# A change to a kernel

A Trainium2 kernel in Tile for eight cores. Each change is traced through the code before it is run; then its result is given, and at the end why.

## The inputs

From the reference program:

~~~python
D_MODEL = 1024
BATCH = 1
SEQ = 2048
DEPTH = 1
N_MEM = 256
GRID_W = 64
HEAD_DIM = 128
D_MIX = 2 * D_MODEL
A_WIDTH = D_MIX // 2
A_HEADS = A_WIDTH // HEAD_DIM
A_KV_HEADS = A_HEADS // 4
A_GROUP = A_HEADS // A_KV_HEADS
A_KV_WIDTH = A_KV_HEADS * HEAD_DIM
Q_BLOCK = 128
ROPE_AXIS_DIM = HEAD_DIM // 2
ROPE_THETA = 10000.0
B_WIDTH = D_MIX // 4
B_HEADS = B_WIDTH // HEAD_DIM
B_QKV_WIDTH = 3 * B_WIDTH
N_DIR = 2
CONV_K = 5
CHUNK = 64
M_WIDTH = D_MIX // 4
M_HEADS = M_WIDTH // HEAD_DIM
IN_WIDTHS = (A_WIDTH, A_KV_WIDTH, A_KV_WIDTH, B_QKV_WIDTH, N_DIR * B_HEADS, N_DIR * B_HEADS, M_WIDTH, D_MIX)
IN_WIDTH = A_WIDTH + 2 * A_KV_WIDTH + B_QKV_WIDTH + 2 * N_DIR * B_HEADS + M_WIDTH + D_MIX
EPS = 1e-6
kernel_name = "hybrid_parallel_axialgqa_gdeltanet_memxattn"
_drawn_inputs = setup_float32
def setup_float32(seed: int = 0) -> dict:
    key = jax.random.key(0)
    ks = jax.random.split(key, 16)
    f32 = jnp.float32
    nrm = lambda k, shp: jax.random.normal(k, shp, f32)
    dt = jnp.exp(jax.random.uniform(ks[8], (DEPTH, N_DIR, B_HEADS), f32, np.log(1e-3), np.log(1e-1)))
    return {
        "x": nrm(ks[0], (BATCH, SEQ, D_MODEL)),
        "mem": nrm(ks[1], (BATCH, N_MEM, D_MODEL)),
        "norm_pre_w": 1.0 + 0.02 * nrm(ks[2], (DEPTH, D_MODEL)),
        "w_in": nrm(ks[3], (DEPTH, D_MODEL, IN_WIDTH)) * D_MODEL ** -0.5,
        "q_norm_w": 1.0 + 0.02 * nrm(ks[4], (DEPTH, HEAD_DIM)),
        "k_norm_w": 1.0 + 0.02 * nrm(ks[5], (DEPTH, HEAD_DIM)),
        "conv_w": nrm(ks[6], (DEPTH, CONV_K, B_QKV_WIDTH)) * CONV_K ** -0.5,
        "a_log": jnp.log(jax.random.uniform(ks[7], (DEPTH, N_DIR, B_HEADS), f32, 1.0, 16.0)),
        "dt_bias": dt + jnp.log(-jnp.expm1(-dt)),
        "delta_norm_w": 1.0 + 0.02 * nrm(ks[9], (DEPTH, HEAD_DIM)),
        "mem_norm_w": 1.0 + 0.02 * nrm(ks[10], (DEPTH, D_MODEL)),
        "w_mem_kv": nrm(ks[11], (DEPTH, D_MODEL, 2 * M_WIDTH)) * D_MODEL ** -0.5,
        "w_out": nrm(ks[12], (DEPTH, D_MIX, D_MODEL)) * D_MIX ** -0.5,
        "norm_post_w": 1.0 + 0.02 * nrm(ks[13], (DEPTH, D_MODEL)),
    }
def setup_float32(seed=0):
    import zlib
    import numpy as np
    out = dict(_drawn_inputs(seed))
    spreads = {}
    factors = {'q_norm_w': 8.0,
     'k_norm_w': 8.0,
     'delta_norm_w': 3.708,
     'mem_norm_w': 8.0,
     'norm_post_w': 3.878}
    for name, (base, spread) in spreads.items():
        noise = np.random.default_rng([zlib.crc32(name.encode()), seed]).standard_normal(out[name].shape)
        drawn = base * np.exp(spread * noise) if base else spread * noise
        out[name] = __import__('jax').numpy.asarray(drawn.astype(out[name].dtype))
    for name, factor in factors.items():
        out[name] = (out[name] * factor).astype(out[name].dtype)
    return out
def setup_inputs():
    return {k: jnp.asarray(v).astype(jnp.bfloat16) for k, v in setup_float32(0).items()}
~~~

## The kernel

This version passes the check below.

~~~python
import math
import ml_dtypes
import numpy as np
import concourse.bass as bass
from concourse import mybir
BF = mybir.dt.bfloat16
F32 = mybir.dt.float32
U16 = mybir.dt.uint16
ACT = mybir.ActivationFunctionType
ALU = mybir.AluOpType
AX = mybir.AxisListType
PSUM = bass.MemoryType.PSUM
GROUP = [list(range(8))]
S = 2048
D = 1024
TOK = 256
NT = 16
EPS = 1e-6
ALL = ("core_a", "core_b", "hbm")
C_MNEG, C_ID, C_BD, C_M5, C_M5T, C_M6T, C_INC = (128 * i for i in range(7))
C_IST = 896
C_MST = 928
C_ROT = 1088
C_SEL = 1216
C_D = 1232
C_W = 1234
def input_shard_spec():
    return {
        "x": (None, ALL, None),
        "w_mem_kv": (None, None, ALL),
        "a_log": (None, "hbm", ("core_a", "core_b")),
        "dt_bias": (None, "hbm", ("core_a", "core_b")),
    }
def _dir_table():
    tab = np.zeros((2, 128, C_W), np.float32)
    r = np.arange(128)
    for d in range(2):
        t = tab[d]
        row, col = r[:, None], r[None, :]
        before = (row < col) if d == 0 else (row > col)
        upto = before | (row == col)
        t[:, C_MNEG : C_MNEG + 128] = np.where(upto, 0.0, -30000.0)
        t[:, C_ID : C_ID + 128] = np.eye(128)
        t[:, C_BD : C_BD + 128] = (row // 32) == (col // 32)
        after = (row > col) if d == 0 else (row < col)
        def lev(l):
            return after & ((row >> l) != (col >> l)) & ((row >> (l + 1)) == (col >> (l + 1)))
        t[:, C_M5 : C_M5 + 128] = lev(5)
        t[:, C_M5T : C_M5T + 128] = lev(5).T
        t[:, C_M6T : C_M6T + 128] = lev(6).T
        t[:, C_INC : C_INC + 128] = upto
        for p in range(128):
            t[p, C_IST + p % 32] = 1.0
        for l in range(5):
            m = lev(l)[:32, :32]
            t[:, C_MST + 32 * l : C_MST + 32 * (l + 1)] = np.tile(m, (4, 1))
        for i in range(128):
            q = (i % 64) // 32
            if q == 0:
                t[i + 32, C_ROT + i] = -1.0
            else:
                t[i - 32, C_ROT + i] = 1.0
        for p in range(64):
            t[p, C_SEL + p // 4] = 1.0
        t[:, C_D] = d
        t[:, C_D + 1] = 1 - d
    return tab.reshape(256, C_W).astype(ml_dtypes.bfloat16)
def _rope_table():
    inv = 10000.0 ** (-np.arange(0, 64, 2, dtype=np.float64) / 64)
    tok = np.arange(S)
    ang = np.zeros((128, S))
    for d in range(128):
        pos = tok // 64 if d < 64 else tok % 64
        ang[d] = pos * inv[d % 32]
    out = np.zeros((8, 128, 2, TOK), np.float32)
    for c in range(8):
        a = ang[:, c * TOK : (c + 1) * TOK]
        out[c, :, 0] = np.cos(a)
        out[c, :, 1] = np.sin(a)
    return out.reshape(1024, 2 * TOK)
def kernel(tc, ins, outs):
    nc = tc.nc
    out = outs[0]
    pe, ve, sc, gp, sy = nc.tensor, nc.vector, nc.scalar, nc.gpsimd, nc.sync
    lowp = nc.allow_low_precision(reason="bf16 operands, fp32 accumulation")
    lowp.__enter__()
    x, mem, w_in = ins["x"], ins["mem"], ins["w_in"]
    dirt = nc.inline_tensor(_dir_table(), name="dirtab")
    ropet = nc.inline_tensor(_rope_table(), name="ropetab")
    pid_s = sy.partition_id()
    dir_a = sc.partition_id() % 2
    import contextlib
    es = contextlib.ExitStack()
    P = es.enter_context(tc.tile_pool(name="main", bufs=1))
    W = es.enter_context(tc.tile_pool(name="wts", bufs=5))
    T2 = es.enter_context(tc.tile_pool(name="tmp2", bufs=2))
    T1 = es.enter_context(tc.tile_pool(name="tmp1", bufs=1))
    PS = es.enter_context(tc.tile_pool(name="ps", bufs=2, space=PSUM))
    PT1 = es.enter_context(tc.tile_pool(name="pt1", bufs=1, space=PSUM))
    pd_open = tc.tile_pool(name="pd", bufs=2, space=PSUM)
    PD = pd_open.__enter__()
    def behind(inst, others):
        for o in others:
            tc.add_manual_dep(
                inst.ins, o.ins.name, mybir.DependencyInfo(mybir.DependencyClass.NoSync, mybir.DependencyReason.DATA), reason="activation table order"
            )
        return inst
    early_ln, silus, late_ln, sends, mids, soft = [], [], [], [], [], []
    def acc(name="s"):
        return PS.tile([128, 1024], F32, name=name, tag="s")
    def after(inst, other):
        tc.add_manual_dep(inst.ins, other.ins.name, mybir.DependencyInfo(mybir.DependencyClass.Sync, mybir.DependencyReason.DATA), reason="load behind exchange")
    def wload(col, tick=None):
        t = W.tile([128, 8, 512], BF, name="w", tag="w")
        ld = sy.dma_start(out=t[:], in_=w_in[0].rearrange("(k p) c -> p k c", p=128)[:, :, col : col + 512])
        if tick is not None:
            after(ld, tick)
        return t
    sc.preload_act_table_set("natural_log_exp_and_others")
    xt = P.tile([128, 2, D], BF, name="xt", tag="xt4")
    for t in range(2):
        sy.dma_start(out=xt[:, t, :], in_=x[0, t * 128 : (t + 1) * 128, :])
    cb = P.tile([128, C_W], BF, name="cb")
    sy.dma_start(out=cb[:], in_=dirt[bass.ds((pid_s % 2) * 128, 128), :])
    vec = P.tile([128, 64], BF, name="vec")
    V_PRE, V_MEM, V_Q, V_K, V_DN, V_AL, V_DT, V_CW = 0, 8, 16, 17, 18, 19, 20, 24
    sc.dma_start(out=vec[:, V_PRE : V_PRE + 8], in_=ins["norm_pre_w"][0].rearrange("(k p) -> p k", p=128))
    wab = P.tile([128, 8, 16], BF, name="wab")
    sc.dma_start(out=wab[:], in_=w_in[0].rearrange("(k p) c -> p k c", p=128)[:, :, 3072:3088])
    wq_b = wload(1536)
    sy.dma_start(out=vec[:, V_MEM : V_MEM + 8], in_=ins["mem_norm_w"][0].rearrange("(k p) -> p k", p=128))
    for nm, c in (("q_norm_w", V_Q), ("k_norm_w", V_K), ("delta_norm_w", V_DN)):
        sy.dma_start(out=vec[:, c : c + 1], in_=ins[nm][0].rearrange("(p o) -> p o", o=1))
    sy.dma_start(out=vec[:, V_AL : V_AL + 1], in_=ins["a_log"][0].to_broadcast([128, 1]))
    sy.dma_start(out=vec[:, V_DT : V_DT + 1], in_=ins["dt_bias"][0].to_broadcast([128, 1]))
    wk_b = wload(2048)
    wv_b = wload(2560)
    memt = P.tile([128, 2, D], BF, name="memt", tag="m4")
    sy.dma_start(out=memt[:], in_=mem[0].rearrange("(t p) d -> p t d", p=128))
    wm = P.tile([128, 8, 128], BF, name="wm", tag="w2")
    sy.dma_start(out=wm[:], in_=ins["w_mem_kv"][0].rearrange("(k p) c -> p k c", p=128))
    cwv = ins["conv_w"][0].rearrange("t (s c) -> s c t", s=3)
    for s in range(3):
        sy.dma_start(
            out=vec[:, V_CW + 5 * s : V_CW + 5 * (s + 1)],
            in_=cwv[s, bass.ds((pid_s // 2) * 128, 128), :],
        )
    rope = P.tile([128, 2, TOK], F32, name="rope", tag="r2")
    sy.dma_start(out=rope[:], in_=ropet[bass.ds(pid_s * 128, 128), :].rearrange("p (a b) -> p a b", a=2))
    w_kv = wload(1024)
    w_z = []
    vf = P.tile([128, 64], F32, name="vf")
    ident = cb[:, C_ID : C_ID + 128]
    ones_bf = P.tile([128, 128], BF, name="ones_bf")
    ve.memset(ones_bf[:], 1.0)
    ones_f = P.tile([128, 128], F32, name="ones_f")
    gp.memset(ones_f[:], 1.0)
    dflag = P.tile([128, 2], F32, name="dflag")
    incf = P.tile([128, 128], F32, name="incf")
    epst = P.tile([128, 1], F32, name="epst")
    gp.memset(epst[:], EPS)
    qkvp = P.tile([128, 3, S + 4], BF, name="qkvp", tag="q12")
    ve.memset(qkvp[:, :, 0:2], 0.0)
    ve.memset(qkvp[:, :, S + 2 : S + 4], 0.0)
    with tc.manual_schedule(engines={mybir.EngineType.PE}):
        def norm_transpose(src, vcol, name):
            junk = T1.tile([128, D], BF, name="junk", tag="junk")
            ss = P.tile([128, 2], F32, name=name + "ss")
            for t in range(2):
                sc.activation(junk[:], src[:, t, :], ACT.Square, accum_out=ss[:, t : t + 1])
            rs = P.tile([128, 2], F32, name=name + "rs")
            sc.activation(rs[:], ss[:], ACT.Ln, scale=1.0 / D, bias=epst[:])
            early_ln.append(sc.activation(rs[:], rs[:], ACT.Exp, scale=-0.5))
            xs = P.tile([128, 2, D], BF, name=name + "xs", tag="xs4")
            for t in range(2):
                ve.tensor_scalar(out=xs[:, t, :], in0=src[:, t, :], scalar1=rs[:, t : t + 1], scalar2=None, op0=ALU.mult)
            ht = P.tile([128, 8, TOK], BF, name=name + "ht", tag="h4" if name == "x" else "mh4")
            for b in range(2):
                tr = PD.tile([128, 4, TOK], BF, name="trx", tag="d")
                for j in range(4):
                    for t in range(2):
                        k = b * 4 + j
                        pe.transpose(tr[:, j, t * 128 : (t + 1) * 128], xs[:, t, k * 128 : (k + 1) * 128], ident)
                for j in range(4):
                    k = b * 4 + j
                    if b == 0:
                        ve.tensor_scalar(out=ht[:, k, :], in0=tr[:, j, :], scalar1=vf[:, vcol + k : vcol + k + 1], scalar2=None, op0=ALU.mult)
                    else:
                        sc.activation(ht[:, k, :], tr[:, j, :], ACT.Copy, scale=vf[:, vcol + k : vcol + k + 1])
            return ht
        ve.tensor_copy(out=vf[:, 0:8], in_=vec[:, 0:8])
        hT = norm_transpose(xt, V_PRE, "x")
        def proj_T(ps, w, wc, start_col):
            for k in range(8):
                mm = pe.matmul(ps[:, start_col : start_col + TOK], lhsT=w[:, k, wc : wc + 128], rhs=hT[:, k, :], start=(k == 0), stop=(k == 7))
            return mm
        send1 = P.tile([128, 8, 768], BF, name="send1", tag="s12")
        sendab = P.tile([128, 8, 4], F32, name="sendab")
        pab = PD.tile([128, 32], F32, name="pab", tag="d")
        for t in range(2):
            for k in range(8):
                pe.matmul(pab[:, t * 16 : t * 16 + 16], lhsT=hT[:, k, t * 128 : (t + 1) * 128], rhs=wab[:, k, :], start=(k == 0), stop=(k == 7))
        for t in range(2):
            for ab in range(2):
                ve.tensor_copy(
                    out=sendab[:, :, t * 2 + ab].rearrange("p (h d) -> p h d", d=2),
                    in_=pab[:, t * 16 + ab * 8 : t * 16 + ab * 8 + 8].rearrange("p (d h) -> p h d", d=2),
                )
        abr = P.tile([128, 8, 4], F32, name="abr")
        with tc.collective(replica_groups=GROUP, shared_outs=[abr[:]], sems=1) as cc:
            (rsem,) = cc.sems
            i1 = cc.remote_dma_broadcast_einops(abr[:], sendab[:], remote_sem=rsem, rearrange="R p S f -> S p R f")
            cc.wait_inc(rsem, i1, acquire=[abr[:]])
        for s, wt in enumerate((wq_b, wk_b, wv_b)):
            ps = acc()
            for j in range(4):
                proj_T(ps, wt, j * 128, j * TOK)
            for hp in range(2):
                dst = send1[:, hp * 4 : hp * 4 + 4, s * TOK : (s + 1) * TOK].rearrange("p (h d) f -> p h d f", d=2)
                src = ps[:, hp * 512 : hp * 512 + 512].rearrange("p (h f) -> p h f", h=2).unsqueeze(2).to_broadcast([128, 2, 2, TOK])
                if hp == 0:
                    sc.copy(dst, src)
                else:
                    sends.append(ve.tensor_copy(out=dst, in_=src))
        ve.tensor_copy(out=vf[:, 16:21], in_=vec[:, 16:21])
        behind(ve.tensor_copy(out=vf[:, 24:39], in_=vec[:, 24:39]), sends)
        ve.tensor_copy(out=dflag[:], in_=cb[:, C_D : C_D + 2])
        ve.tensor_copy(out=incf[:], in_=cb[:, C_INC : C_INC + 128])
        with tc.collective(replica_groups=GROUP, shared_outs=[qkvp[:]], sems=1, stream=1) as cc:
            (rsem,) = cc.sems
            i2 = cc.remote_dma_broadcast_einops(
                qkvp[:, :, 2 : S + 2], send1[:].rearrange("p S (s f) -> p S s f", s=3), remote_sem=rsem, rearrange="R p S s f -> S p s (R f)"
            )
            cc.wait_inc(rsem, i2, acquire=[qkvp[:]])
        def rope_consts(vcol, scale, name):
            wv = vf[:, vcol : vcol + 1]
            cs = P.tile([128, TOK], BF, name=name + "c")
            ve.tensor_scalar(out=cs[:], in0=rope[:, 0, :], scalar1=wv, scalar2=scale, op0=ALU.mult, op1=ALU.mult)
            rt = P.tile([128, 128], BF, name=name + "r")
            ve.tensor_scalar(out=rt[:], in0=cb[:, C_ROT : C_ROT + 128], scalar1=wv, scalar2=None, op0=ALU.mult)
            sn = P.tile([128, TOK], BF, name=name + "s")
            ve.tensor_scalar(out=sn[:], in0=rope[:, 1, :], scalar1=scale, scalar2=None, op0=ALU.mult)
            return cs, sn, rt
        rk_c = rope_consts(V_K, 1.0, "rk")
        rq_c = rope_consts(V_Q, 128.0**-0.5, "rq")
        def rope_norm(ps, prt, pss, consts, dst, en):
            cs, sn, rt = consts
            raw = T2.tile([128, 512], BF, name="raw", tag="raw")
            (ve.tensor_copy if en is ve else sc.copy)(out=raw[:], in_=ps)
            sq = T2.tile([128, 512], BF, name="sq", tag="sq")
            sc.activation(sq[:], ps, ACT.Square)
            pe.matmul(prt, lhsT=rt[:], rhs=raw[:], start=True, stop=True)
            pe.matmul(pss, lhsT=ones_bf[:], rhs=sq[:], start=True, stop=True)
            rb = T2.tile([128, 512], F32, name="rsb", tag="rsb")
            behind(sc.activation(rb[:], pss, ACT.Ln, scale=1.0 / 128, bias=epst[:]), late_ln)
            ex = sc.activation(rb[:], rb[:], ACT.Exp, scale=-0.5)
            t1 = T2.tile([128, 512], F32, name="rt1", tag="rt1")
            v = lambda a: a.rearrange("p (h f) -> p h f", h=2)
            en.tensor_tensor(out=v(t1[:]), in0=v(raw[:]), in1=cs[:].unsqueeze(1).to_broadcast([128, 2, TOK]), op=ALU.mult)
            t2 = T1.tile([128, 512], F32, name="rt2", tag="junk")
            ve.tensor_tensor(out=v(t2[:]), in0=v(prt), in1=sn[:].unsqueeze(1).to_broadcast([128, 2, TOK]), op=ALU.mult)
            en.tensor_tensor(out=t1[:], in0=t1[:], in1=t2[:], op=ALU.add)
            en.tensor_tensor(out=dst, in0=t1[:], in1=rb[:], op=ALU.mult)
            return ex
        behind(ve.tensor_copy(out=vf[:, 8:16], in_=vec[:, 8:16]), sends[:2])
        mT = norm_transpose(memt, V_MEM, "m")
        send2 = T2.tile([128, 1280], BF, name="send2", tag="pp")
        pm = acc("pm")
        for t in range(2):
            for k in range(8):
                pe.matmul(pm[:, t * 128 : (t + 1) * 128], lhsT=mT[:, k, t * 128 : (t + 1) * 128], rhs=wm[:, k, :], start=(k == 0), stop=(k == 7))
        sc.copy(send2[:, 1024:1280], pm[:, 0:256])
        pk = acc("pk")
        for g in range(2):
            proj_T(pk, w_kv, g * 128, g * TOK)
        pv = acc("pv")
        for t in range(2):
            for k in range(8):
                pe.matmul(pv[:, t * 256 : (t + 1) * 256], lhsT=hT[:, k, t * 128 : (t + 1) * 128], rhs=w_kv[:, k, 256:512], start=(k == 0), stop=(k == 7))
        early_ln.append(rope_norm(pk[:, 0:512], pk[:, 512:1024], pv[:, 512:1024], rk_c, send2[:, 0:512], ve))
        sc.copy(send2[:, 512:1024], pv[:, 0:512])
        kv = P.tile([128, 8, 1280], BF, name="kv")
        with tc.collective(replica_groups=GROUP, shared_outs=[kv[:]], sems=1, stream=2) as cc:
            (rsem,) = cc.sems
            i1 = cc.remote_dma_broadcast_einops(kv[:], send2[:], remote_sem=rsem, repeat="R p f -> S p R f")
            cc.wait_inc(rsem, i1, acquire=[kv[:]])
        abf = abr[:].rearrange("p r (t a) -> p a (r t)", a=2)
        abo = P.tile([128, 2, 16], F32, name="abo")
        abt = P.tile([128, 2, 16], F32, name="abt")
        first = ve.tensor_scalar(out=abo[:], in0=abf, scalar1=dflag[:, 1:2], scalar2=None, op0=ALU.mult)
        behind(first, sends)
        first = ve.tensor_scalar(out=abt[:], in0=abf[:, :, ::-1], scalar1=dflag[:, 0:1], scalar2=None, op0=ALU.mult)
        behind(first, sends)
        ve.tensor_tensor(out=abo[:], in0=abo[:], in1=abt[:], op=ALU.add)
        spx = P.tile([128, 2, 16], F32, name="spx")
        ve.tensor_scalar(out=spx[:, 0, :], in0=abo[:, 0, :], scalar1=vf[:, V_DT : V_DT + 1], scalar2=None, op0=ALU.add)
        ve.tensor_scalar(out=spx[:, 1, :], in0=abo[:, 1, :], scalar1=-1.0, scalar2=None, op0=ALU.mult)
        spa = P.tile([128, 2, 16], F32, name="spa")
        sc.activation(spa[:], spx[:], ACT.Abs)
        sc.activation(spa[:], spa[:], ACT.Exp, scale=-1.0)
        early_ln.append(sc.activation(spa[:], spa[:], ACT.Ln, bias=1.0))
        ve.scalar_tensor_tensor(out=spa[:], in0=spx[:], scalar=0.0, in1=spa[:], op0=ALU.max, op1=ALU.add)
        eal = P.tile([128, 1], F32, name="eal")
        early_ln.append(sc.activation(eal[:], vf[:, V_AL : V_AL + 1], ACT.Exp))
        gt = P.tile([128, 16], F32, name="gt")
        ve.tensor_scalar(out=gt[:], in0=spa[:, 0, :], scalar1=eal[:], scalar2=-1.0, op0=ALU.mult, op1=ALU.mult)
        pg = PD.tile([128, 32], F32, name="pg", tag="d")
        pe.matmul(pg[:, 0:16], lhsT=incf[:], rhs=gt[:], start=True, stop=True)
        pe.matmul(pg[:, 16:32], lhsT=ones_f[:], rhs=gt[:], start=True, stop=True)
        gc = P.tile([128, 32], F32, name="gc")
        ve.tensor_copy(out=gc[:], in_=pg[:])
        dg = P.tile([128, 15, 128], BF, name="dg", tag="d4")
        gp.tensor_tensor(
            out=dg[:], in0=ident.unsqueeze(1).to_broadcast([128, 15, 128]), in1=vf[:, V_CW : V_CW + 15].unsqueeze(2).to_broadcast([128, 15, 128]), op=ALU.mult
        )
        qs = P.tile([128, 3, S], BF, name="qs", tag="s12")
        slot_off = [(dir_a * (15 - 2 * t) + t) * 128 for t in range(NT)]
        for t in range(NT):
            pc = PD.tile([128, 3, 128], F32, name="pc", tag="d")
            for s in range(3):
                for a in range(5):
                    lastc = pe.matmul(pc[:, s, :], lhsT=dg[:, s * 5 + a, :], rhs=qkvp[:, s, t * 128 + a : t * 128 + a + 128], start=(a == 0), stop=(a == 4))
            silus.append(behind(sc.activation(qs[:, :, bass.ds(slot_off[t], 128)], pc[:], ACT.Silu), early_ln))
        tick = silus[0]
        w_q = [wload(0, tick), wload(512, tick)]
        w_mq = wload(3088, tick)
        for i in range(4):
            w_z.append(wload(3600 + 512 * i, tick))
        w_o = []
        for i in range(4):
            t = W.tile([128, 4, D], BF, name="w", tag="w")
            sy.dma_start(out=t[:], in_=ins["w_out"][0, i * 512 : (i + 1) * 512, :].rearrange("(k p) c -> p k c", p=128))
            w_o.append(t)
        npw = P.tile([128, D], BF, name="npw")
        sy.dma_start(out=npw[:], in_=ins["norm_post_w"][0:1, :].to_broadcast([128, D]))
    late_ln.append(behind(sc.preload_act_table_set("natural_log_exp_and_others"), silus))
    lastg = lastc
    qT = P.tile([128, 8, TOK], BF, name="qT")
    for hb in range(2):
        ps = acc("pq0")
        for j in range(4):
            proj_T(ps, w_q[hb], j * 128, j * TOK)
        ph = acc("pq1")
        for h in range(2):
            cs = slice(h * 512, h * 512 + 512)
            mids.append(rope_norm(ps[:, cs], ps[:, cs], ph[:, cs], rq_c, qT[:, hb * 4 + h * 2 : hb * 4 + h * 2 + 2, :].rearrange("p h f -> p (h f)"), gp))
    sqd = P.tile([128, 2, S], BF, name="sqd", tag="e8")
    pss = PD.tile([128, 32], F32, name="pss2", tag="d")
    behind(sc.activation(sqd[:, 1], qs[:, 1], ACT.Square), late_ln)
    ve.tensor_tensor(out=sqd[:, 0], in0=qs[:, 0], in1=qs[:, 0], op=ALU.mult)
    for s in (0, 1):
        for t in range(NT):
            c = s * 16 + t
            pe.matmul(pss[:, c : c + 1], lhsT=sqd[:, s, t * 128 : (t + 1) * 128], rhs=ones_bf[:, 0:1], start=True, stop=True)
    lnr = P.tile([128, 32], F32, name="lnr")
    behind(sc.activation(lnr[:], pss[:], ACT.Ln, bias=epst[:]), late_ln)
    ve.tensor_scalar(out=lnr[:], in0=lnr[:], scalar1=-0.5, scalar2=None, op0=ALU.mult)
    lnrq, lnrk = lnr[:, 0:16], lnr[:, 16:32]
    crr = P.tile([128, 3, 16], F32, name="crr")
    ve.tensor_tensor(out=crr[:, 0, :], in0=lnrk, in1=gc[:, 0:16], op=ALU.subtract)
    ve.scalar_tensor_tensor(out=crr[:, 1, :], in0=lnrq, scalar=-0.5 * math.log(128.0), in1=gc[:, 0:16], op0=ALU.add, op1=ALU.add)
    ve.tensor_tensor(out=crr[:, 2, :], in0=lnrk, in1=gc[:, 0:16], op=ALU.add)
    ve.tensor_tensor(out=crr[:, 2, :], in0=crr[:, 2, :], in1=spa[:, 1, :], op=ALU.subtract)
    scl = P.tile([128, 5, 16], F32, name="scl")
    ve.tensor_tensor(out=scl[:, 0, :], in0=crr[:, 0, :], in1=gc[:, 16:32], op=ALU.add)
    ve.tensor_copy(out=scl[:, 1:3, :], in_=crr[:, 1:3, :])
    ve.tensor_copy(out=scl[:, 3, :], in_=gc[:, 16:32])
    ve.tensor_scalar(out=scl[:, 4, :], in0=spa[:, 1, :], scalar1=-1.0, scalar2=None, op0=ALU.mult)
    sce = P.tile([128, 5, 16], F32, name="sce")
    mids.append(sc.activation(sce[:], scl[:], ACT.Exp))
    kt_s, r2_s, kb_s, dc_s, bv_s = (sce[:, i, :] for i in range(5))
    r2b = P.tile([128, 16], BF, name="r2b")
    ve.tensor_copy(out=r2b[:], in_=r2_s)
    rows = P.tile([128, 3, 16, 4], BF, name="rows")
    gp.memset(rows[:], 1.0)
    for i, o in ((0, 0), (1, 2), (2, 2)):
        ve.tensor_copy(out=rows[:, i, :, o], in_=crr[:, i, :])
        ve.tensor_tensor(out=rows[:, i, :, o + 1], in0=crr[:, i, :], in1=rows[:, i, :, o], op=ALU.subtract)
    prw = PD.tile([64, 3, 128], BF, name="prw", tag="d")
    for i in range(3):
        pe.transpose(prw[:, i, :], rows[:, i].rearrange("p t f -> p (t f)"), ident)
    r12 = P.tile([64, 256], BF, name="r12")
    ve.tensor_copy(out=r12[:], in_=prw[:, 1:3, :].rearrange("p a b -> p (a b)"))
    ltx = P.tile([64, 16, 128], BF, name="ltx", tag="d4")
    lt0 = P.tile([64, 128], BF, name="lt0")
    ve.tensor_copy(out=lt0[:], in_=prw[:, 0, :])
    for h in range(4):
        hs = slice(h * 4, h * 4 + 4)
        (ve, ve, ve, gp)[h].tensor_tensor(
            out=ltx[:, hs],
            in0=lt0[:].unsqueeze(1).to_broadcast([64, 4, 128]),
            in1=cb[0:64, C_SEL + h * 4 : C_SEL + h * 4 + 4].unsqueeze(2).to_broadcast([64, 4, 128]),
            op=ALU.mult,
        )
    mneg2 = cb[:, C_MNEG : C_MNEG + 128]
    E = P.tile([128, 16, 2, 128], BF, name="E", tag="e8")
    GE = P.tile([128, 16, 2, 128], BF, name="GE", tag="ge8")
    for tp in range(8):
        pe_t = PD.tile([128, 2, 2, 128], F32, name="pet", tag="d")
        for j in range(2):
            t = tp * 2 + j
            dst = pe_t[:, j].rearrange("p a b -> p (a b)")
            pe.matmul(dst, lhsT=ltx[:, t, :], rhs=r12[:], start=True, stop=False)
            pe.matmul(pe_t[:, j], lhsT=ident, rhs=mneg2.unsqueeze(1).to_broadcast([128, 2, 128]), start=False, stop=True)
        mids.append(sc.activation(E[:, tp * 2 : tp * 2 + 2], pe_t[:], ACT.Exp))
        pg_t = PD.tile([128, 2, 2, 128], F32, name="pgt", tag="d")
        for j in range(2):
            t = tp * 2 + j
            ts = slice(t * 128, (t + 1) * 128)
            pe.matmul(pg_t[:, j], lhsT=qs[:, 1, ts], rhs=qs[:, 0:2, ts], start=True, stop=True)
        ve.tensor_tensor(out=GE[:, tp * 2 : tp * 2 + 2], in0=pg_t[:], in1=E[:, tp * 2 : tp * 2 + 2], op=ALU.mult)
    q12 = P.tile([128, 3, 16, 128], BF, name="q12", tag="q12")
    LTbd, qhT, uu = q12[:, 0], q12[:, 1], q12[:, 2]
    for h in range(2):
        ts = slice(h * 8, h * 8 + 8)
        ve.tensor_tensor(out=LTbd[:, ts], in0=GE[:, ts, 1, :], in1=cb[:, C_BD : C_BD + 128].unsqueeze(1).to_broadcast([128, 8, 128]), op=ALU.mult)
    x3 = P.tile([128, 3, 16, 32], BF, name="x3", tag="xt4")
    Xst, XTs, Yn = x3[:, 0], x3[:, 1], x3[:, 2]
    Xbd = P.tile([128, 16, 128], BF, name="Xbd", tag="m4")
    XTb = P.tile([128, 16, 128], BF, name="XTb", tag="xs4")
    gp.tensor_copy(out=Xst, in_=cb[:, C_IST : C_IST + 32].unsqueeze(1).to_broadcast([128, 16, 32]))
    bd4 = cb[:, C_BD : C_BD + 128].rearrange("p (b c) -> p b c", b=4)
    def expand(dst, src, t0, n):
        for t in range(t0, t0 + n, n):
            ve.tensor_tensor(
                out=dst[:, t : t + n].rearrange("p t (b c) -> p t b c", b=4),
                in0=src[:, t : t + n].unsqueeze(2).to_broadcast([128, n, 4, 32]),
                in1=bd4.unsqueeze(1).to_broadcast([128, n, 4, 32]),
                op=ALU.mult,
            )
    for l in range(5):
        msk = cb[:, C_MST + 32 * l : C_MST + 32 * (l + 1)].bitcast(U16)
        for h in range(2):
            t0 = h * 8
            ts = slice(t0, t0 + 8)
            mb = msk.unsqueeze(1).to_broadcast([128, 8, 32])
            py = PD.tile([128, 8, 32], F32, name="py", tag="d")
            for t in range(t0, t0 + 8):
                pe.matmul(py[:, t - t0, :], lhsT=LTbd[:, t, :], rhs=Xst[:, t, :], start=True, stop=True)
            sc.activation(Yn[:, ts], py[:], ACT.Copy, scale=-1.0)
            if l == 0:
                ve.copy_predicated(Xst[:, ts], mb, Yn[:, ts])
            else:
                pz = PD.tile([128, 8, 32], F32, name="pz", tag="d")
                for t in range(t0, t0 + 8):
                    pe.matmul(pz[:, t - t0, :], lhsT=XTb[:, t, :], rhs=Yn[:, t, :], start=True, stop=True)
                ve.copy_predicated(Xst[:, ts], mb, pz[:])
            ve.transpose(XTs[:, ts].rearrange("p t c -> p (t c)"), Xst[:, ts].rearrange("p t c -> p (t c)"))
            expand(XTb, XTs, t0, 8)
            if l == 4:
                expand(Xbd, Xst, t0, 8)
    Y5 = P.tile([128, 16, 128], BF, name="Y5", tag="mh4")
    m5 = cb[:, C_M5 : C_M5 + 128].bitcast(U16).unsqueeze(1).to_broadcast([128, 4, 128])
    m5t = cb[:, C_M5T : C_M5T + 128].bitcast(U16).unsqueeze(1).to_broadcast([128, 4, 128])
    m6t = cb[:, C_M6T : C_M6T + 128].bitcast(U16).unsqueeze(1).to_broadcast([128, 4, 128])
    def grp():
        return PD.tile([128, 4, 128], F32, name="pgrp", tag="d")
    for lev in (5, 6):
        for q in range(4):
            ts = slice(q * 4, q * 4 + 4)
            py = grp()
            for j in range(4):
                pe.matmul(py[:, j, :], lhsT=GE[:, q * 4 + j, 1, :], rhs=Xbd[:, q * 4 + j, :], start=True, stop=True)
            sc.activation(Y5[:, ts], py[:], ACT.Copy, scale=-1.0)
            if lev == 5:
                pz = grp()
                for j in range(4):
                    pe.matmul(pz[:, j, :], lhsT=XTb[:, q * 4 + j, :], rhs=Y5[:, q * 4 + j, :], start=True, stop=True)
                ve.copy_predicated(Xbd[:, ts], m5, pz[:])
            pz = grp()
            for j in range(4):
                pe.matmul(pz[:, j, :], lhsT=Y5[:, q * 4 + j, :], rhs=XTb[:, q * 4 + j, :], start=True, stop=True)
            ve.copy_predicated(XTb[:, ts], m5t if lev == 5 else m6t, pz[:])
    kvb = P.tile([128, 2, 16, 128], BF, name="kvb", tag="e8")
    kbt, vbt = kvb[:, 0], kvb[:, 1]
    ktl = P.tile([128, 16, 128], BF, name="ktl", tag="d4")
    wT = P.tile([128, 16, 128], BF, name="wT", tag="m4")
    wtok = P.tile([128, 16, 128], BF, name="wtok", tag="mh4")
    MT = P.tile([128, 16, 128], BF, name="MT", tag="xt4")
    for q in range(4):
        ts = slice(q * 4, q * 4 + 4)
        ptr = PD.tile([128, 2, 4, 128], BF, name="ptr", tag="d")
        for j in range(4):
            t = q * 4 + j
            for s in range(2):
                pe.transpose(ptr[:, s, j, :], qs[:, 1 + s, t * 128 : (t + 1) * 128], ident)
        def bc(a):
            return a[:, ts].unsqueeze(2).to_broadcast([128, 4, 128])
        ve.tensor_tensor(out=kbt[:, ts], in0=ptr[:, 0], in1=bc(kb_s), op=ALU.mult)
        ve.tensor_tensor(out=ktl[:, ts], in0=ptr[:, 0], in1=bc(kt_s), op=ALU.mult)
        ve.tensor_tensor(out=vbt[:, ts], in0=ptr[:, 1], in1=bc(bv_s), op=ALU.mult)
        pq = grp()
        for j in range(4):
            t = q * 4 + j
            pe.matmul(pq[:, j, :], lhsT=r2b[:, t : t + 1].to_broadcast([128, 128]), rhs=ident, start=True, stop=True)
        ve.tensor_tensor(out=qhT[:, ts], in0=pq[:], in1=qs[:, 0, q * 512 : (q + 1) * 512].rearrange("p (a b) -> p a b", a=4), op=ALU.mult)
    for q in range(4):
        ts = slice(q * 4, q * 4 + 4)
        pu = grp()
        for j in range(4):
            t = q * 4 + j
            pe.matmul(pu[:, j, :], lhsT=XTb[:, t, :], rhs=vbt[:, t, :], start=True, stop=True)
        sc.copy(uu[:, ts], pu[:])
        pw = grp()
        for j in range(4):
            t = q * 4 + j
            pe.matmul(pw[:, j, :], lhsT=kbt[:, t, :], rhs=XTb[:, t, :], start=True, stop=True)
        sc.copy(wT[:, ts], pw[:])
        pw = grp()
        for j in range(4):
            t = q * 4 + j
            pe.matmul(pw[:, j, :], lhsT=XTb[:, t, :], rhs=kbt[:, t, :], start=True, stop=True)
        sc.copy(wtok[:, ts], pw[:])
        pw = grp()
        for j in range(4):
            t = q * 4 + j
            pe.matmul(pw[:, j, :], lhsT=wtok[:, t, :], rhs=ktl[:, t, :], start=True, stop=True)
        sc.activation(MT[:, ts], pw[:], ACT.Copy, scale=-1.0)
    send3 = P.tile([128, S], BF, name="send3", tag="e8")
    st_f = [P.tile([128, 128], F32, name=f"stf{i}") for i in range(2)]
    st_b = [P.tile([128, 128], BF, name=f"stb{i}") for i in range(2)]
    gp.memset(st_f[0][:], 0.0)
    gp.memset(st_b[0][:], 0.0)
    for t in range(NT):
        sf, sb, sfn, sbn = st_f[t % 2], st_b[t % 2], st_f[(t + 1) % 2], st_b[(t + 1) % 2]
        if t < NT - 1:
            p3 = PD.tile([128, 128], F32, name="p3", tag="d")
            pe.matmul(p3[:], lhsT=ktl[:, t, :], rhs=uu[:, t, :], start=True, stop=False)
            pe.matmul(p3[:], lhsT=MT[:, t, :], rhs=sb[:], start=False, stop=True)
            dct = dc_s[:, t : t + 1]
            ve.scalar_tensor_tensor(out=sbn[:], in0=sf[:], scalar=dct, in1=p3[:], op0=ALU.mult, op1=ALU.add)
            ve.scalar_tensor_tensor(out=sfn[:], in0=sf[:], scalar=dct, in1=p3[:], op0=ALU.mult, op1=ALU.add)
        p1 = PD.tile([128, 128], F32, name="p1", tag="d")
        pe.matmul(p1[:], lhsT=wT[:, t, :], rhs=sb[:], start=True, stop=True)
        vn = T2.tile([128, 128], BF, name="vn", tag="vn")
        ve.tensor_tensor(out=vn[:], in0=uu[:, t, :], in1=p1[:], op=ALU.subtract)
        p2 = PD.tile([128, 128], F32, name="p2", tag="d")
        pe.matmul(p2[:], lhsT=sb[:], rhs=qhT[:, t, :], start=True, stop=False)
        pe.matmul(p2[:], lhsT=vn[:], rhs=GE[:, t, 0, :], start=False, stop=True)
        sc.copy(send3[:, bass.ds(slot_off[t], 128)], p2[:])
    rec3 = P.tile([128, 8, TOK], BF, name="rec3", tag="s12")
    with tc.collective(replica_groups=GROUP, shared_outs=[rec3[:]], sems=1) as cc:
        (rsem,) = cc.sems
        i1 = cc.remote_dma_broadcast_einops(rec3[:], send3[:].rearrange("p (S f) -> p S f", S=8), remote_sem=rsem, rearrange="R p S f -> S p R f")
        cc.wait_inc(rsem, i1, acquire=[rec3[:]])
    mixT = P.tile([128, 16, TOK], BF, name="mixT")
    mqT = P.tile([128, 4, TOK], BF, name="mqT", tag="w2")
    ps = acc("pmq")
    for j in range(4):
        proj_T(ps, w_mq, j * 128, j * TOK)
    sc.activation(mqT[:].rearrange("p h f -> p (h f)"), ps[:], ACT.Copy, scale=128.0**-0.5)
    gz = P.tile([128, 16, TOK], BF, name="gz")
    for b in range(4):
        ps = acc()
        for j in range(4):
            proj_T(ps, w_z[b], j * 128, j * TOK)
        gb = gz[:, 4 * b : 4 * b + 4, :].rearrange("p h f -> p (h f)")
        sc.copy(gb, ps[:])
    pd_open.__exit__(None, None, None)
    PX = es.enter_context(tc.tile_pool(name="px", bufs=1, space=PSUM))
    gates = [behind(sc.activation(gz[:, 8 * b : 8 * b + 8], gz[:, 8 * b : 8 * b + 8], ACT.Silu), mids) for b in (1, 0)]
    (behind(sc.preload_act_table_set("natural_log_exp_and_others"), gates))
    mkT = P.tile([128, 4, 256], BF, name="mkT", tag="r2")
    ptr = PT1.tile([128, 4, 256], BF, name="ptm", tag="tr")
    for h in range(4):
        for mt in range(2):
            behind(pe.transpose(ptr[:, h, mt * 128 : (mt + 1) * 128], kv[:, h, 1024 + mt * 128 : 1024 + (mt + 1) * 128], ident), [lastg])
    ve.tensor_copy(out=mkT[:], in_=ptr[:])
    def finish(po, rsum, blk0, qt):
        rinv = T2.tile([128, 4], F32, name="rinv", tag="rinv")
        ve.reciprocal(out=rinv[:], in_=rsum)
        rib = T2.tile([128, 4], BF, name="rib", tag="rib")
        ve.tensor_copy(out=rib[:], in_=rinv[:])
        pr = PT1.tile([128, 4, 128], F32, name="pr", tag="tr")
        for h in range(4):
            pe.matmul(pr[:, h, :], lhsT=rib[:, h : h + 1].to_broadcast([128, 128]), rhs=ident, start=True, stop=True)
        gt_ = T1.tile([128, 4, 128], F32, name="gtt", tag="junk")
        qsl = slice(qt * 128, (qt + 1) * 128)
        ve.tensor_tensor(out=gt_[:], in0=pr[:], in1=gz[:, blk0 : blk0 + 4, qsl], op=ALU.mult)
        ve.tensor_tensor(out=mixT[:, blk0 : blk0 + 4, qsl], in0=po[:], in1=gt_[:], op=ALU.mult)
    for qt in range(2):
        qsl = slice(qt * 128, (qt + 1) * 128)
        rsum = T2.tile([128, 4], F32, name="rsm", tag="rsm")
        pmT = T1.tile([128, 2, 4, 128], BF, name="pmT", tag="pmT")
        ptr = PT1.tile([128, 2, 4, 128], BF, name="ptm2", tag="tr")
        ps = acc("pms")
        for h in range(4):
            pe.matmul(ps[:, h * 256 : (h + 1) * 256], lhsT=mqT[:, h, qsl], rhs=mkT[:, h, :], start=True, stop=True)
        nm = T2.tile([128, 4], F32, name="nmm", tag="nmm")
        ve.tensor_reduce(out=nm[:], in_=ps[:].rearrange("p (h m) -> p h m", h=4), axis=AX.X, op=ALU.max, negate=True)
        pm_ = T2.tile([128, 4, 256], BF, name="pms", tag="pp")
        for h in range(4):
            behind(
                sc.activation(pm_[:, h, :], ps[:, h * 256 : (h + 1) * 256], ACT.Exp, bias=nm[:, h : h + 1], accum_out=rsum[:, h : h + 1]), soft
            )
            for mt in range(2):
                pe.transpose(ptr[:, mt, h, :], pm_[:, h, mt * 128 : (mt + 1) * 128], ident)
        ve.tensor_copy(out=pmT[:], in_=ptr[:])
        po = PT1.tile([128, 4, 128], F32, name="po", tag="po")
        for h in range(4):
            for mt in range(2):
                pe.matmul(po[:, h, :], lhsT=kv[:, 4 + h, 1024 + mt * 128 : 1024 + (mt + 1) * 128], rhs=pmT[:, mt, h, :], start=(mt == 0), stop=(mt == 1))
        finish(po, rsum[:], 12, qt)
    x2 = P.tile([128, 2, D], BF, name="x2", tag="xt4")
    sy.dma_start(out=x2[:], in_=x[0].rearrange("(t p) d -> p t d", p=128))
    ov = out[0].rearrange("(r q p) d -> q p r d", r=8, q=2)
    pys = [None, None]
    maxes = []
    def delta_out():
        obv = P.tile([128, 2, 4, TOK], F32, name="obv", tag="q12")
        ob, orv = obv[:, 0], obv[:, 1]
        r3 = rec3[:].rearrange("p (h d) f -> p h d f", d=2)
        behind(ve.tensor_tensor(out=ob, in0=r3[:, :, 0, :], in1=r3[:, :, 1, :], op=ALU.add), maxes)
        osq = T2.tile([128, 4, TOK], BF, name="osq", tag="fin")
        sc.activation(osq[:], ob, ACT.Square)
        for b in range(2):
            ps = PT1.tile([128, 512], F32, name="pob", tag="tr")
            pe.matmul(ps[:], lhsT=ones_bf[:], rhs=osq[:, 2 * b : 2 * b + 2].rearrange("p h f -> p (h f)"), start=True, stop=True)
            sc.activation(orv[:, 2 * b : 2 * b + 2].rearrange("p h f -> p (h f)"), ps[:], ACT.Ln, scale=1.0 / 128, bias=epst[:])
        sc.activation(orv, orv, ACT.Exp, scale=-0.5)
        ve.scalar_tensor_tensor(out=ob, in0=ob, scalar=vf[:, V_DN : V_DN + 1], in1=orv, op0=ALU.mult, op1=ALU.mult)
        ve.tensor_tensor(out=mixT[:, 8:12, :], in0=ob, in1=gz[:, 8:12, :], op=ALU.mult)
    def scores(u):
        qt, g, h = u // 8, (u // 4) % 2, u % 4
        mx = T2.tile([128, 2], F32, name="mx", tag="mx")
        nm = T2.tile([128, 1], F32, name="nma", tag="nma")
        halves = []
        for c in range(2):
            if u >= 6 and (2 * u + c) % 3 == 2:
                ps = PX.tile([128, 1024], F32, name="sx", tag="x")
            else:
                ps = acc("sc")
            for k in range(2):
                r = 4 * c + 2 * k
                pe.matmul(
                    ps[:, k * 512 : (k + 1) * 512].rearrange("p (r f) -> p r f", r=2),
                    lhsT=qT[:, g * 4 + h, qt * 128 : (qt + 1) * 128],
                    rhs=kv[:, r : r + 2, g * 256 : (g + 1) * 256],
                    start=True,
                    stop=True,
                )
            maxes.append(ve.tensor_reduce(out=mx[:, c : c + 1], in_=ps[:], axis=AX.X, op=ALU.max))
            halves.append(ps)
        ve.tensor_reduce(out=nm[:], in_=mx[:], axis=AX.X, op=ALU.max, negate=True)
        return halves, nm
    def project(qt, blocks):
        if pys[qt] is None:
            py = acc(f"py{qt}")
            pys[qt] = [py[:, 0:512], py[:, 512:1024]]
        for b in blocks:
            for c in range(2):
                pe.matmul(
                    pys[qt][c],
                    lhsT=mixT[:, b, qt * 128 : (qt + 1) * 128],
                    rhs=w_o[b // 4][:, b % 4, c * 512 : (c + 1) * 512],
                    start=(b == 12),
                    stop=(b == 7),
                )
    def emit(qt):
        ss = T2.tile([128, 2], F32, name="oss", tag="oss")
        junk = T1.tile([128, 2, 512], BF, name="ojk", tag="junk")
        for c in range(2):
            sc.activation(junk[:, c], pys[qt][c], ACT.Square, accum_out=ss[:, c : c + 1])
        rs = T2.tile([128, 1], F32, name="ors", tag="ors")
        ve.tensor_tensor(out=rs[:], in0=ss[:, 0:1], in1=ss[:, 1:2], op=ALU.add)
        sc.activation(rs[:], rs[:], ACT.Ln, scale=1.0 / D, bias=epst[:])
        sc.activation(rs[:], rs[:], ACT.Exp, scale=-0.5)
        yo = T2.tile([128, D], F32, name="yo", tag="pp")
        fin = T2.tile([128, D], BF, name="fin", tag="fin")
        for c in range(2):
            cs = slice(c * 512, (c + 1) * 512)
            ve.scalar_tensor_tensor(out=yo[:, cs], in0=pys[qt][c], scalar=rs[:], in1=npw[:, cs], op0=ALU.mult, op1=ALU.mult)
            ve.tensor_tensor(out=fin[:, cs], in0=yo[:, cs], in1=x2[:, qt, cs], op=ALU.add)
            ev = P.tile([128, 8, 512], BF, name=f"ev{qt}{c}", tag="e8" if c == 0 else "ge8")
            with tc.collective(replica_groups=GROUP, shared_outs=[ev[:]], sems=1, stream=1 + c) as cc:
                (rsem,) = cc.sems
                i1 = cc.remote_dma_broadcast_einops(ev[:], fin[:, cs], remote_sem=rsem, repeat="R p f -> S p R f")
                cc.wait_inc(rsem, i1, acquire=[ev[:]])
            sy.dma_start(out=ov[qt, :, :, cs], in_=ev[:])
    nxt = scores(0)
    for u in range(16):
        qt, g, h = u // 8, (u // 4) % 2, u % 4
        halves, nm = nxt
        if h == 0:
            rsum = T2.tile([128, 4], F32, name="rsa", tag="rsa")
            po = PT1.tile([128, 4, 128], F32, name="po", tag="po")
        if h % 2 == 0:
            pT = T2.tile([128, 16, 2, 128], BF, name="pT", tag="pT")
        r2 = T2.tile([128, 2], F32, name="r2", tag="r2")
        pp = T2.tile([128, S], BF, name="pp", tag="pp")
        for c in range(2):
            sc.activation(pp[:, c * 1024 : (c + 1) * 1024], halves[c][:], ACT.Exp, bias=nm[:], accum_out=r2[:, c : c + 1])
        if u == 10:
            project(0, [12, 13, 14, 15, 8, 9, 10, 11, 0, 1, 2, 3, 4, 5, 6, 7])
            emit(0)
        if u < 15:
            nxt = scores(u + 1)
        else:
            project(1, [12, 13, 14, 15, 8, 9, 10, 11, 0, 1, 2, 3])
        ve.tensor_tensor(out=rsum[:, h : h + 1], in0=r2[:, 0:1], in1=r2[:, 1:2], op=ALU.add)
        for b in range(2):
            tr = PT1.tile([128, 8, 128], BF, name="tr", tag="tr")
            for j in range(8):
                kt = b * 8 + j
                pe.transpose(tr[:, j, :], pp[:, kt * 128 : (kt + 1) * 128], ident)
            if b == 0 or u < 6:
                sc.copy(pT[:, b * 8 : b * 8 + 8, h % 2, :], tr[:])
            else:
                ve.tensor_copy(out=pT[:, b * 8 : b * 8 + 8, h % 2, :], in_=tr[:])
        if h % 2 == 1:
            for kt in range(16):
                r, t = kt // 2, kt % 2
                pe.matmul(po[:, h - 1 : h + 1, :], lhsT=kv[:, r, 512 + t * 256 + g * 128 : 512 + t * 256 + (g + 1) * 128], rhs=pT[:, kt], start=(kt == 0), stop=(kt == 15))
        if h == 3:
            finish(po, rsum[:], g * 4, qt)
        if u == 8:
            delta_out()
    project(1, [4, 5, 6, 7])
    emit(1)
    es.close()
    lowp.__exit__(None, None, None)
~~~

## The check

Each version is built for the chip and then run in the instruction-level simulator with its race detector on. The run must end, and the outputs must be finite and agree with the reference within bounds. A version can fail by a data race, a semaphore race, a deadlock, NaN or inf, wrong values, a read of memory that it has not written, or a refusal by the build. The simulator fills memory that was never written with NaN and refuses most reads of bytes that still belong to an earlier tile. Tile gives a tile its slot at its first write; tiles of one tag take their slots in the order in which the code first writes them, while other ready work may be reordered; a deadlock over slots is found when the kernel is built.

## Change 1, to the kernel above

~~~diff
--- before.py
+++ after.py
@@ -95,6 +95,7 @@
     W = es.enter_context(tc.tile_pool(name="wts", bufs=5))
     T2 = es.enter_context(tc.tile_pool(name="tmp2", bufs=2))
     T1 = es.enter_context(tc.tile_pool(name="tmp1", bufs=1))
+    T3 = es.enter_context(tc.tile_pool(name="tmp3", bufs=3))
     PS = es.enter_context(tc.tile_pool(name="ps", bufs=2, space=PSUM))
     PT1 = es.enter_context(tc.tile_pool(name="pt1", bufs=1, space=PSUM))
     pd_open = tc.tile_pool(name="pd", bufs=2, space=PSUM)
@@ -163,6 +164,11 @@
     ve.memset(qkvp[:, :, 0:2], 0.0)
     ve.memset(qkvp[:, :, S + 2 : S + 4], 0.0)
     with tc.manual_schedule(engines={mybir.EngineType.PE}):
+        warm = P.tile([128, 512], BF, name="warm", tag="h4")
+        gp.memset(warm[:], 0.0)
+        pwarm = acc("pwarm")
+        for i in range(14):
+            pe.matmul(pwarm[:, 0:512], lhsT=warm[:, 0:128], rhs=warm[:], start=True, stop=True)
         def norm_transpose(src, vcol, name):
             junk = T1.tile([128, D], BF, name="junk", tag="junk")
             ss = P.tile([128, 2], F32, name=name + "ss")
@@ -606,6 +612,7 @@
     ov = out[0].rearrange("(r q p) d -> q p r d", r=8, q=2)
     pys = [None, None]
     maxes = []
+    LATE = 6
     def delta_out():
         obv = P.tile([128, 2, 4, TOK], F32, name="obv", tag="q12")
         ob, orv = obv[:, 0], obv[:, 1]
@@ -620,32 +627,9 @@
         sc.activation(orv, orv, ACT.Exp, scale=-0.5)
         ve.scalar_tensor_tensor(out=ob, in0=ob, scalar=vf[:, V_DN : V_DN + 1], in1=orv, op0=ALU.mult, op1=ALU.mult)
         ve.tensor_tensor(out=mixT[:, 8:12, :], in0=ob, in1=gz[:, 8:12, :], op=ALU.mult)
-    def scores(u):
-        qt, g, h = u // 8, (u // 4) % 2, u % 4
-        mx = T2.tile([128, 2], F32, name="mx", tag="mx")
-        nm = T2.tile([128, 1], F32, name="nma", tag="nma")
-        halves = []
-        for c in range(2):
-            if u >= 6 and (2 * u + c) % 3 == 2:
-                ps = PX.tile([128, 1024], F32, name="sx", tag="x")
-            else:
-                ps = acc("sc")
-            for k in range(2):
-                r = 4 * c + 2 * k
-                pe.matmul(
-                    ps[:, k * 512 : (k + 1) * 512].rearrange("p (r f) -> p r f", r=2),
-                    lhsT=qT[:, g * 4 + h, qt * 128 : (qt + 1) * 128],
-                    rhs=kv[:, r : r + 2, g * 256 : (g + 1) * 256],
-                    start=True,
-                    stop=True,
-                )
-            maxes.append(ve.tensor_reduce(out=mx[:, c : c + 1], in_=ps[:], axis=AX.X, op=ALU.max))
-            halves.append(ps)
-        ve.tensor_reduce(out=nm[:], in_=mx[:], axis=AX.X, op=ALU.max, negate=True)
-        return halves, nm
     def project(qt, blocks):
         if pys[qt] is None:
-            py = acc(f"py{qt}")
+            py = slot(f"py{qt}")
             pys[qt] = [py[:, 0:512], py[:, 512:1024]]
         for b in blocks:
             for c in range(2):
@@ -677,45 +661,110 @@
                 i1 = cc.remote_dma_broadcast_einops(ev[:], fin[:, cs], remote_sem=rsem, repeat="R p f -> S p R f")
                 cc.wait_inc(rsem, i1, acquire=[ev[:]])
             sy.dma_start(out=ov[qt, :, :, cs], in_=ev[:])
-    nxt = scores(0)
-    for u in range(16):
-        qt, g, h = u // 8, (u // 4) % 2, u % 4
-        halves, nm = nxt
-        if h == 0:
-            rsum = T2.tile([128, 4], F32, name="rsa", tag="rsa")
-            po = PT1.tile([128, 4, 128], F32, name="po", tag="po")
-        if h % 2 == 0:
-            pT = T2.tile([128, 16, 2, 128], BF, name="pT", tag="pT")
-        r2 = T2.tile([128, 2], F32, name="r2", tag="r2")
-        pp = T2.tile([128, S], BF, name="pp", tag="pp")
-        for c in range(2):
-            sc.activation(pp[:, c * 1024 : (c + 1) * 1024], halves[c][:], ACT.Exp, bias=nm[:], accum_out=r2[:, c : c + 1])
-        if u == 10:
-            project(0, [12, 13, 14, 15, 8, 9, 10, 11, 0, 1, 2, 3, 4, 5, 6, 7])
-            emit(0)
-        if u < 15:
-            nxt = scores(u + 1)
-        else:
-            project(1, [12, 13, 14, 15, 8, 9, 10, 11, 0, 1, 2, 3])
-        ve.tensor_tensor(out=rsum[:, h : h + 1], in0=r2[:, 0:1], in1=r2[:, 1:2], op=ALU.add)
-        for b in range(2):
-            tr = PT1.tile([128, 8, 128], BF, name="tr", tag="tr")
-            for j in range(8):
-                kt = b * 8 + j
-                pe.transpose(tr[:, j, :], pp[:, kt * 128 : (kt + 1) * 128], ident)
-            if b == 0 or u < 6:
-                sc.copy(pT[:, b * 8 : b * 8 + 8, h % 2, :], tr[:])
+    free = ["s", "s"]
+    held = {}
+    def slot(name):
+        kind = free.pop(0)
+        t = acc(name) if kind == "s" else PX.tile([128, 1024], F32, name=name, tag="x")
+        held[name] = kind
+        return t
+    def give(name):
+        free.append(held.pop(name))
+    units = [{} for _ in range(16)]
+    ahead = [0]
+    def scores(limit):
+        while free and ahead[0] < limit:
+            i = ahead[0]
+            ahead[0] += 1
+            u, c = i // 2, i % 2
+            un = units[u]
+            qt, g, h = u // 8, (u // 4) % 2, u % 4
+            if c == 0:
+                un["mx"] = T3.tile([128, 2], F32, name="mx", tag="mx")
+                un["nm"] = T3.tile([128, 1], F32, name="nma", tag="nma")
+                un["ps"] = []
+            ps = slot(f"sc{i}")
+            for k in range(2):
+                r = 4 * c + 2 * k
+                pe.matmul(
+                    ps[:, k * 512 : (k + 1) * 512].rearrange("p (r f) -> p r f", r=2),
+                    lhsT=qT[:, g * 4 + h, qt * 128 : (qt + 1) * 128],
+                    rhs=kv[:, r : r + 2, g * 256 : (g + 1) * 256],
+                    start=True,
+                    stop=True,
+                )
+            maxes.append(ve.tensor_reduce(out=un["mx"][:, c : c + 1], in_=ps[:], axis=AX.X, op=ALU.max))
+            un["ps"].append(ps)
+            if c == 1:
+                ve.tensor_reduce(out=un["nm"][:], in_=un["mx"][:], axis=AX.X, op=ALU.max, negate=True)
+    def weigh(u, c):
+        un = units[u]
+        sc.activation(un["pp"][:, c * 1024 : (c + 1) * 1024], un["ps"][c][:], ACT.Exp, bias=un["nm"][:], accum_out=un["r2"][:, c : c + 1])
+        give(f"sc{2 * u + c}")
+    def flip(u, b):
+        un = units[u]
+        un["tr"] = PT1.tile([128, 8, 128], BF, name="tr", tag="tr")
+        for j in range(8):
+            kt = b * 8 + j
+            pe.transpose(un["tr"][:, j, :], un["pp"][:, kt * 128 : (kt + 1) * 128], ident)
+    def keep(u, b, eng):
+        un = units[u]
+        (sc.copy if eng is sc else ve.tensor_copy)(un["pT"][:, b * 8 : b * 8 + 8, u % 2, :], un["tr"][:])
+    def values(u, half):
+        un = units[u]
+        g, h = (u // 4) % 2, u % 4
+        for kt in range(half * 8, half * 8 + 8):
+            r, t = kt // 2, kt % 2
+            pe.matmul(
+                un["po"][:, h - 1 : h + 1, :],
+                lhsT=kv[:, r, 512 + t * 256 + g * 128 : 512 + t * 256 + (g + 1) * 128],
+                rhs=un["pT"][:, kt],
+                start=(kt == 0),
+                stop=(kt == 15),
+            )
+        if half == 1 and h == 3:
+            finish(un["po"], un["rsum"][:], g * 4, u // 8)
+    first = [12, 13, 14, 15, 8, 9, 10, 11, 0, 1, 2, 3]
+    with tc.manual_schedule(engines={mybir.EngineType.PE, mybir.EngineType.Activation, mybir.EngineType.DVE}):
+        scores(2)
+        for u in range(16):
+            un = units[u]
+            if u % 4 == 0:
+                un["rsum"] = T2.tile([128, 4], F32, name="rsa", tag="rsa")
+                un["po"] = PT1.tile([128, 4, 128], F32, name="po", tag="po")
             else:
-                ve.tensor_copy(out=pT[:, b * 8 : b * 8 + 8, h % 2, :], in_=tr[:])
-        if h % 2 == 1:
-            for kt in range(16):
-                r, t = kt // 2, kt % 2
-                pe.matmul(po[:, h - 1 : h + 1, :], lhsT=kv[:, r, 512 + t * 256 + g * 128 : 512 + t * 256 + (g + 1) * 128], rhs=pT[:, kt], start=(kt == 0), stop=(kt == 15))
-        if h == 3:
-            finish(po, rsum[:], g * 4, qt)
-        if u == 8:
-            delta_out()
-    project(1, [4, 5, 6, 7])
-    emit(1)
+                un["rsum"], un["po"] = units[u - 1]["rsum"], units[u - 1]["po"]
+            un["pT"] = T2.tile([128, 16, 2, 128], BF, name="pT", tag="pT") if u % 2 == 0 else units[u - 1]["pT"]
+            un["r2"] = T3.tile([128, 2], F32, name="r2", tag="r2")
+            un["pp"] = T2.tile([128, S], BF, name="pp", tag="pp")
+            if u == LATE:
+                free.append("x")
+            lim = min(32, 2 * u + 5)
+            weigh(u, 0)
+            if u == 10:
+                project(0, first + [4, 5, 6, 7])
+                emit(0)
+                give("py0")
+            scores(lim)
+            if u == 15:
+                project(1, first)
+            flip(u, 0)
+            weigh(u, 1)
+            scores(lim)
+            if u % 2 == 1 and u > 1:
+                pass
+            keep(u, 0, sc)
+            pair = u - 1 - u % 2
+            if pair > 0:
+                values(pair, u % 2)
+            flip(u, 1)
+            keep(u, 1, sc if u < LATE or u % 4 == 1 else ve)
+            ve.tensor_tensor(out=un["rsum"][:, u % 4 : u % 4 + 1], in0=un["r2"][:, 0:1], in1=un["r2"][:, 1:2], op=ALU.add)
+            if u == 8:
+                delta_out()
+        values(15, 0)
+        values(15, 1)
+        project(1, [4, 5, 6, 7])
+        emit(1)
     es.close()
     lowp.__exit__(None, None, None)
~~~

### Trace

**Step 1. The diff, hunk by hunk.**
- Pools: adds SBUF pool `T3`, bufs=3.
- Warm-up: `warm` [128,512] bf16 on tag `h4`; `pwarm` on PSUM tag `s`; 14 matmuls.
- `LATE = 6`.
- Old `scores` goes; `project` takes its PSUM from `slot`, not `acc`.
- New `free`/`held`/`slot`/`give` over two `s` slots and the `x` slot. `mx`, `nma`, `r2` move to `T3`.
- The loop becomes `weigh`, `flip`, `keep`, `values`; `values` lags by a pair. PE, Activation and DVE are scheduled by hand, so code order is queue order there.

**Step 2. Warm-up.** `gp.memset(warm[:], 0.0)` writes all 512 columns before the matmuls read `warm[:, 0:128]` and `warm[:]`. The output is 512 fp32, one bank, each matmul with `start=True`. Could `hT`, also on `h4`, overwrite `warm` early? It is a later tile of the tag, first written by `ve.tensor_scalar(out=ht[:, k, :]`, and gets the slot only when the 14 matmuls are done. Those wait only on the memset. `pwarm` is never read; its slot returns to `s` for a later `acc()`. No loop of waits forms.

**Step 3. Space.** `warm` (1,024 B) sits inside the 4,096 B slot of `h4`. `T3` is 3 tags × 3 × 32 B = 288 B; the same three tags leave `T2`, 3 × 2 × 32 = 192 B. Growth is 96 B. Is the total near the limit? In bytes per partition:
- `main`: large tags xt4, m4, xs4, h4, mh4, d4 4,096 each = 24,576; q12 12,320; s12 12,288; kv 20,480; e8 and ge8 16,384; mixT and gz 16,384; qT 4,096; w2, r2, npw 6,144; cb 2,496; rope constants 2,560; states 1,536; the remaining small tiles about 5,248. Together about 124,512.
- `wts`: 5 × 8,192 = 40,960.
- `tmp2`: 2 × 20,960 = 41,920 after the move.
- `tmp1`: junk 2,048 + pmT 2,048 = 4,096.
- `tmp3`: 288.

The sum is 211,776. The Trainium skill's SBUF page gives about 208 KiB usable, so about 1,200 B remain. PSUM: `s` 4 banks, `tr` and `po` 2, `pd` or later `px` 2, making 8.

**Step 4. PSUM slots by hand.** Does `free.pop(0)` ever meet an empty list, or does a score reuse a tile still to be read?
- `scores(2)`: sc0 and sc1 on s,s; free empty.
- u=0, lim 5: `weigh(0,0)` gives s, sc2 takes it; `weigh(0,1)` gives s, sc3 takes it.
- This repeats through u=5: ahead=14, sc12 and sc13 held.
- u=6: free [x]; `weigh(6,0)` makes [x,s]; lim 17: sc14 on x, sc15 on s; after `weigh(6,1)`, sc16 on s. ahead=17.
- u=7, lim 19: sc17 on x, sc18 on s. u=8: sc19 s, sc20 x. u=9: sc21 s, sc22 s.
- u=10: `weigh(10,0)` frees x; `project(0, ...)` takes x as py0; `give("py0")` comes after `emit(0)`; sc23 takes x, sc24 takes s.
- u=13, lim 31: sc29 x, sc30 s. u=14, lim 32: sc31 s; then free [x].
- u=15: free [x,s]; py1 takes x.

The while loop guards on `free`, and both `project` calls find an entry. Every `give` follows the last reader in code order, so each new first write waits only on instructions already queued.

**Step 5. Is `nm` written before `weigh` reads it?** `nm` of unit u is reduced when half 2u+1 is scored. Unit 1: sc3 at the end of u=0, before `weigh(1,0)`. Unit 10: sc21 at u=9. Unit 15: sc31 at u=14. All precede the reader. At u, `scores` may open unit u+2, so `mx` and `nma` span at most units u to u+2, three slots, and the tile three units back had its last reader queued earlier. `r2` is read by the `rsum` add of the same trip.

**Step 6. Transposes and `tr`.** `flip(u,0)` comes before `weigh(u,1)`: does it read unwritten `pp`? It takes kt 0..7, columns 0..1023, which `weigh(u,0)` wrote. `flip(u,1)` takes 1024..2047 after `weigh(u,1)`. `un["tr"]` is replaced only after `keep(u,0)` was queued. With one `tr` slot, PE at u=5 runs flip(5,0), scores, values(3,1), the `pr` matmuls, flip(5,1). `pr` waits on ACT's keep(5,0), whose ACT predecessors are weigh(5,0) and weigh(5,1); it also waits on DVE's `rib`, whose DVE predecessors are maxima of scores already on PE. flip(5,1) waits on DVE's `gt_`, queued before. Every edge points backwards in code order, so the three in-order queues cannot close a cycle.

**Step 7. Lagged `values`.** `pair = u - 1 - u % 2`: u=0,1 give −1; u=2,3 give 1; u=8,9 give 7; u=14,15 give 13; 15 follows the loop. Every odd unit gets halves 0 and 1, and `start=(kt == 0)`, `stop=(kt == 15)` span both. Does another `start` clear the bank between halves? The PSUM page says a first matmul clears bits over its whole bank; in between, PE writes `tr`, `s`, `x` and py, all other banks. The second pair's start clears the first pair's bits in `po`, but that pair is complete and its data stays.

**Step 8. Lifetimes under the lag.** `pT` has two slots: the tile of u=4 is first written at keep(4,0), and slot 0's last reader was values(1,1) at u=3. At u=6 the slot needs values(3,1), u=5. `po` has one slot: the tile named at u=4 is first written by values(5,0) at u=6, after `finish` of u=3 at u=5. `rsum` of u=0..3 is read at u=5 while u=4's sits in the second slot; the third comes at u=8. `pp`: `yo` at u=10 needs pp9, whose flip(9,1) is queued.

**Step 9. Is `mixT` complete for `project`?** qt 0: blocks 0–3 at u=5, 4–7 at u=9, 8–11 by `delta_out` at u=8, 12–15 earlier; read at u=10. qt 1: blocks 0–3 at u=13, read at u=15; 4–7 after `values(15, 1)`, read last. The accumulation starts at 12 and stops at 7 in both.

**Step 10. `emit` and `delta_out` in fixed order.** At u=10 ACT has weigh(10,0), two Squares, Ln, Exp, then weigh(10,1); sc23 on PE waits for emit's DVE reads of x, which wait on that Ln and Exp. None waits on sc23. `delta_out` waits on `rec3`, made from work before the block. The queue that `cc.wait_inc` uses is not printed; its result `ev` is read only by `sy.dma_start`, so no visible compute instruction hangs on it.

**Step 11. Weighing.** Operands stay legal: GpSimd touches only SBUF, and the PSUM copies go out by ACT and DVE. No fault was found. Riskiest is the reuse of x by py0 and then sc23 in in-order queues; `give("py0")` after `emit(0)` closes it. What remains is thin SBUF room and the unprinted behaviour of the manual schedule around collectives. The forecast is a pass.

Verdict before the run: it passes the check (chance of passing: 85 in 100).

### Result

The version passed the check.

## Why change 1 passed

A near version deadlocked:

~~~text
concourse.bass_interp.DeadlockException: Deadlock detected!
Tile warm_169 (needed by I-170, InstMemset from kernel.py::168) is waiting for a slot of tag 'w2' of pool 'main' (bufs=1); all of that tag's slots are held by wm_146.
Tile mxs_387 (needed by I-388, InstTensorScalarPtr from kernel.py::182) is waiting for a slot of tag 'xs4' of pool 'main' (bufs=1); all of that tag's slots are held by xxs_194.
If the tiles on a line above must be live at the same time, raise bufs= for their tag or give some of them another tag.
Core 0, ins I-172, InstMatmult from kernel.py::171 deadlocked waiting for instruction I-170, InstMemset from kernel.py::168 to complete in instruction I-172
[cut]
~~~

From that version to this one:

~~~diff
--- before.py
+++ after.py
@@ -165,5 +165,5 @@
     ve.memset(qkvp[:, :, S + 2 : S + 4], 0.0)
     with tc.manual_schedule(engines={mybir.EngineType.PE}):
-        warm = P.tile([128, 512], BF, name="warm", tag="w2")
+        warm = P.tile([128, 512], BF, name="warm", tag="h4")
         gp.memset(warm[:], 0.0)
         pwarm = acc("pwarm")
~~~

The change could most easily have broken at the warm-up's slot. `warm` is written by `gp.memset(warm[:], 0.0)`, and the 14 warm-up matmuls stand at the head of the PE stream, whose order is the code's order inside `manual_schedule`. So whatever that memset waits for, all later PE work waits for too.

With `tag="h4"` it waits for no slot. `warm` is the first tile of that tag. The only other one, `xht`, is written later in `norm_transpose` and needs only the 14 matmuls to finish.

The near version used `tag="w2"`, where `wm` had already been written by `sy.dma_start(out=wm[:], ...)`. The message says so: warm_169, needed by I-170, waits for a slot held by wm_146, and I-172 waits for I-170. `wm` is released only after its readers, the `pm` matmuls with `rhs=wm[:, k, :]`, which stand behind I-172 on PE. That closes the cycle. The line about mxs_387 and xxs_194 is likely a consequence: the transposes that read `xxs` also stand behind I-172.

The rule is one slot per bufs=1 tag, taken at first write and freed after the last access. The check's text gives the first write and the message gives the single slot; neither prints the release, which in Tile depends on every access to the tile.

On a chip. No chip run of this version is shown, and a pass in the simulator leaves that open.

The trace in hindsight. The forecast was right. Step 2 decided it, but only partly: it says the matmuls "wait only on the memset" and never asks what slot the memset itself waits for; that `warm` is the first tile of `h4` is what closes it. The 211,776 B total, the roughly 1,200 B left and the order of sc14 to sc31 recount. Step 10 left open the queue of `cc.wait_inc`; by itself it holds no engine here, so that doubt falls away. The pass settles the thin SBUF room for this build.

To carry over. When a tile is added at the head of an engine stream with fixed order and put on an existing bufs=1 tag, check whether an earlier tile of that tag is already written and whether its last reader stands later on the same engine.
